# A change to a kernel

A Trainium2 kernel in Tile for eight cores. Each change is traced through the code before it is run; then its result is given, and at the end why.

## The inputs

From the reference program:

~~~python
D_MODEL = 1024
BATCH = 1
SEQ = 512
DEPTH = 1
N_META = 16
D_FF = 2816
RET_HEADS = 4
RET_DK = 256
RET_DV = 512
RET_CHUNK = 128
ATT_HEADS = 8
ATT_DH = 128
IDX_HEADS = 8
IDX_DH = 64
TOPK_MAX = 256
DSA_QBLOCK = 32
ROPE_THETA = 10000.0
EPS = 1e-6
RET_QK = RET_HEADS * RET_DK
RET_V = RET_HEADS * RET_DV
ATT_W = ATT_HEADS * ATT_DH
IDX_Q = IDX_HEADS * IDX_DH
IN_SPLITS = (RET_QK, RET_QK, RET_V, RET_V, ATT_W, ATT_W, ATT_W, IDX_Q, IDX_DH, IDX_HEADS, D_MODEL, D_MODEL)
D_IN = sum(IN_SPLITS)
kernel_name = 'hybrid_retention_dsa_macaron'
_drawn_inputs = setup_float32
def setup_float32(seed: int = 0) -> dict:
    key = jax.random.key(0)
    ks = jax.random.split(key, 16)
    f32 = jnp.float32
    def dense(k, fan_in, fan_out):
        return jax.random.normal(k, (DEPTH, fan_in, fan_out), f32) * fan_in ** -0.5
    def gain(k, shape):
        return 1.0 + 0.02 * jax.random.normal(k, shape, f32)
    return {
        'x': jax.random.normal(ks[0], (BATCH, SEQ, D_MODEL), f32),
        'meta_tokens': jax.random.normal(ks[1], (N_META, D_MODEL), f32),
        'ffn1_norm': gain(ks[2], (DEPTH, D_MODEL)),
        'ffn1_w_gate': dense(ks[3], D_MODEL, D_FF),
        'ffn1_w_up': dense(ks[4], D_MODEL, D_FF),
        'ffn1_w_down': dense(ks[5], D_FF, D_MODEL),
        'mix_norm': gain(ks[6], (DEPTH, D_MODEL)),
        'w_in': dense(ks[7], D_MODEL, D_IN),
        'w_ret_out': dense(ks[8], RET_V, D_MODEL),
        'w_att_out': dense(ks[9], ATT_W, D_MODEL),
        'w_mix_out': dense(ks[10], D_MODEL, D_MODEL),
        'ffn2_norm': gain(ks[11], (DEPTH, D_MODEL)),
        'ffn2_w_gate': dense(ks[12], D_MODEL, D_FF),
        'ffn2_w_up': dense(ks[13], D_MODEL, D_FF),
        'ffn2_w_down': dense(ks[14], D_FF, D_MODEL),
        'final_norm': gain(ks[15], (D_MODEL,)),
    }
def setup_float32(seed=0):
    import zlib
    import numpy as np
    out = dict(_drawn_inputs(seed))
    spreads = {}
    factors = {'ffn1_norm': 5.001, 'mix_norm': 3.563, 'ffn2_norm': 7.467, 'final_norm': 2.86}
    for name, (base, spread) in spreads.items():
        noise = np.random.default_rng([zlib.crc32(name.encode()), seed]).standard_normal(out[name].shape)
        drawn = base * np.exp(spread * noise) if base else spread * noise
        out[name] = __import__('jax').numpy.asarray(drawn.astype(out[name].dtype))
    for name, factor in factors.items():
        out[name] = (out[name] * factor).astype(out[name].dtype)
    return out
def setup_inputs():
    return {k: jnp.asarray(v).astype(jnp.bfloat16) for k, v in setup_float32(0).items()}
~~~

## The kernel

This version passes the check below. Parts that the changes do not touch are left out, as marked.

~~~python
import ml_dtypes
import numpy as np
import concourse.bass as bass
from concourse import mybir
from concourse.kernels.custom_comms import mesh
from concourse.kernels.custom_comms.operand import DstId, remote_transfer
from concourse.libnrt import PhysicalAddress, get_dma_mask_from_physical, logical_to_physical_core_id
BF = mybir.dt.bfloat16
HF = mybir.dt.float16
F32 = mybir.dt.float32
ALU = mybir.AluOpType
ACTF = mybir.ActivationFunctionType
AX = mybir.AxisListType
N_META = 16
SEQ = 512
T = SEQ + N_META
EPS = 1e-6
NEG = -1e30
HALVES = ((0, 256), (256, 272))
NT = (32, 34)
O_RQ, O_RK, O_RV, O_RG = 0, 1024, 2048, 4096
O_AQ, O_AK, O_AV = 6144, 7168, 8192
O_IQ, O_IK, O_IW, O_GR, O_GA = 9216, 9728, 9792, 9800, 10824
def input_shard_spec():
    c = ("core_a", "core_b", "hbm")
    return {
        "ffn1_w_gate": (None, None, c),
        "ffn1_w_up": (None, None, c),
        "ffn1_w_down": (None, c, None),
        "ffn2_w_gate": (None, None, c),
        "ffn2_w_up": (None, None, c),
        "ffn2_w_down": (None, c, None),
        "w_ret_out": (None, c, None),
    }
def _tables():
# ... lines 36 to 39 left out
    def rope(d, reps, pp):
        f = (10000.0 ** (-np.arange(0, d, 2, dtype=np.float64) / d)).astype(np.float32)
        ang = (f[:, None] * pp.astype(np.float32)[None, :]).astype(np.float64)
        return np.stack([np.tile(np.cos(ang), (reps, 1)), np.tile(np.sin(ang), (reps, 1))], 1)
# ... lines 44 to 79 left out
def kernel(tc, ins, outs):
    nc = tc.nc
    groups = [list(range(8))]
    tabs = {k: nc.inline_tensor(np.ascontiguousarray(v), name="tab_" + k) for k, v in _tables().items()}
# ... lines 84 to 86 left out
    def xchg(out, in_, stream, rearrange=None, repeat=None, sizes=None):
        mesh.tile_mesh_einops_device(
            tc, out, in_, rearrange=rearrange, repeat=repeat, sizes=sizes, replica_groups=groups, stream=stream
        )
# ... lines 91 to 111 left out
    ):
        def acc(shape, dt=F32, name="acc"):
            return PS.tile(shape, dt, name=name, tag="acc")
        def aux(shape, dt=F32, name="aux"):
            return PX.tile(shape, dt, name=name, tag="aux")
        def tf(shape, name):
            return TM.tile(shape, F32, name=name, tag="f", bufs=4)
        def th(shape, name, dt=HF):
            return TM.tile(shape, dt, name=name, tag="h", bufs=8)
        gate = [None]
        def raw(i):
            return getattr(i, "ins", i)
        def after(inst):
            gate[0] = raw(inst)
        def load(out, in_, eng=None):
            d = (eng or nc.sync).dma_start(out=out, in_=in_)
            if gate[0] is not None:
                tc.add_manual_dep(
                    raw(d),
                    gate[0].name,
                    mybir.DependencyInfo(mybir.DependencyClass.Sync, mybir.DependencyReason.DATA),
                    reason="pace the loads",
                )
                gate[0] = None
            return d
        mm = nc.tensor.matmul
        TT = nc.vector.tensor_tensor
        act_fn = nc.scalar.activation
        def table(name):
            nc.scalar.preload_act_table_set(name)
        LNEXP, SILU, ARS = "natural_log_exp_and_others", "silu_and_others", "abs_reciprocal_sqrt_and_small"
        bigA = S.tile([128, 2, 8, T], BF, name="bigA", tag="A")
        xT, xsq = bigA[:, 0], bigA[:, 1]
        bigB = S.tile([128, 2, 8 * T], HF, name="bigB", tag="B")
        part1 = bigB[:, 1]
        bigC = S.tile([128, 2, 8 * T], HF, name="bigC", tag="C")
        rcv1, u1 = bigC[:, 0], bigC[:, 1]
        bigD = S.tile([128, 2, 8 * T], HF, name="bigD", tag="D")
        u2 = bigD[:, 0]
        wiq = bigD[:, 1, 0:4096].bitcast(BF).rearrange("p (k f) -> p k f", k=8)
        act1 = S.tile([128, 3 * T], HF, name="act1", tag="act")
        def region(ap, hf, k=8):
            lo, n = HALVES[hf]
            return ap[:, k * lo : k * (lo + n)]
        def half(ap, hf, k=8):
            return region(ap, hf, k).rearrange("p (k t) -> p k t", k=k)
        def blocks(ap, hf):
            return region(ap, hf).rearrange("p (R k t) -> p R k t", R=8, k=8)
        with tc.manual_schedule(engines={mybir.EngineType.PE, mybir.EngineType.Activation, mybir.EngineType.SP}):
            nrm = S.tile([32, 128], BF, name="nrm")
            nc.gpsimd.dma_start(out=nrm[0:8, :], in_=ins["ffn1_norm"][0].rearrange("(k p) -> k p", p=128))
            trib = S.tile([128, 2, 128], BF, name="trib")
            nc.gpsimd.dma_start(out=trib[:], in_=tabs["trib"][:])
            wg1 = W.tile([128, 8, 352], BF, name="wg1", tag="wg")
            wu1 = W.tile([128, 8, 352], BF, name="wu1", tag="wu")
            wd1 = W.tile([128, 3, 1024], BF, name="wd1", tag="wd")
            for kk in range(4):
                nc.sync.dma_start_transpose(
                    out=xT[:, 2 * kk : 2 * kk + 2, 0:SEQ], in_=ins["x"][0][:, 256 * kk : 256 * kk + 256]
                )
            nc.sync.dma_start_transpose(out=xT[:, :, SEQ:T], in_=ins["meta_tokens"][:, :])
            wgr = ins["ffn1_w_gate"][0].rearrange("(k p) f -> p k f", p=128)
            wur = ins["ffn1_w_up"][0].rearrange("(k p) f -> p k f", p=128)
            for kk in range(4):
                eng = nc.sync if kk else nc.scalar
                load(wg1[:, 2 * kk : 2 * kk + 2, :], wgr[:, 2 * kk : 2 * kk + 2, :], eng)
                load(wu1[:, 2 * kk : 2 * kk + 2, :], wur[:, 2 * kk : 2 * kk + 2, :], eng)
            def load_down(wd, src):
                load(wd[:, 0:2, :], src[0:256, :].rearrange("(j p) d -> p j d", p=128))
                load(wd[32:128, 2, :], src[256:352, :])
            eyes = S.tile([128, 2, 128], HF, name="eyes")
            load(eyes[:], tabs["eyes"][:])
            for i, nm in enumerate(("mix_norm", "ffn2_norm", "final_norm")):
                v = ins[nm] if nm == "final_norm" else ins[nm][0]
                load(nrm[8 * i + 8 : 8 * i + 16, :], v.rearrange("(k p) -> k p", p=128))
            eye16, i4 = eyes[:, 0, :], eyes[:, 1, :]
            tri, eyeb = trib[:, 0, :], trib[:, 1, :]
            nc.gpsimd.memset(wd1[0:32, 2, :], 0.0)
            load_down(wd1, ins["ffn1_w_down"][0])
            win = ins["w_in"][0].rearrange("(k p) f -> p k f", p=128)
            def load_win(name, off, n, mul=None, div=1, tag=None):
                t = W.tile([128, 8, n], BF, name=name, tag=tag or name)
                idx = off if mul is None else (pid // div if div > 1 else pid) * mul + off
                load(t[:], win[:, :, bass.ds(idx, n)] if mul is not None else win[:, :, off : off + n])
                return t
            wik = W.tile([128, 8, 2, 64], BF, name="wik")
            load(wik[:, :, 0, :], win[:, :, O_IK : O_IK + 64])
            load(wik[:, :, 1, :], win[:, :, O_IK : O_IK + 64])
            rot = S.tile([128, 2, 128], HF, name="rot")
            load(rot[:], tabs["rot"][:])
            ctab = {
                "att": S.tile([128, 2, T], HF, name="c_att", tag="c_att"),
                "ret": S.tile([128, 2, T], BF, name="c_ret", tag="c_ret"),
            }
            cown = S.tile([128, 2, 64], HF, name="cown")
            load(cown[:], tabs["idx_own"][bass.ds(pid, 1)].rearrange("o p c t -> (o p) c t"))
            wak = load_win("wak", O_AK, 128, 128)
            load(ctab["att"][:], tabs["att"][:])
            wiw = load_win("wiw", O_IW, 8)
            load(wiq, win[:, :, O_IQ : O_IQ + 512])
            onesb = S.tile([128, 128], BF, name="onesb")
            nc.gpsimd.memset(onesb[:], 1.0)
            epst = S.tile([128, 1], F32, name="epst")
            nc.vector.memset(epst[:], EPS)
            gT = S.tile([128, 32], F32, name="gT")
            def gains(i):
                return gT[:, 8 * i : 8 * i + 8]
            def gain_b(i, n):
                return gains(i).unsqueeze(2).to_broadcast([128, 8, n])
            zb = S.tile([128, 512], BF, name="zb")
            nc.vector.memset(zb[:], 0.0)
            wps = aux([128, 512], name="warm")
            def warm(n):
                for _ in range(n):
                    mm(wps[:], lhsT=onesb[:], rhs=zb[:], start=True, stop=True, skip_group_check=True)
            warm(8)
            pg = aux([128, 8], BF)
            nc.tensor.transpose(pg[:], nrm[0:8, :], eyeb[0:8, 0:8])
            nc.vector.tensor_copy(out=gT[:, 0:8], in_=pg[:])
            def rsqrt_act(out, in_, scale):
                act_fn(out=out, in_=in_, func=ACTF.Abs_reciprocal_sqrt, scale=scale, bias=epst[0 : out.shape[0], :])
            table(ARS)
            for k in range(8):
                parts = (slice(0, SEQ),) if k < 6 else (slice(0, 256), slice(256, SEQ))
                for c in parts:
                    if k % 2 == 0:
                        act_fn(out=xsq[:, k, c], in_=xT[:, k, c], func=ACTF.Square)
                    else:
                        TT(out=xsq[:, k, c], in0=xT[:, k, c], in1=xT[:, k, c], op=ALU.mult)
            act_fn(out=xsq[:, :, SEQ:T], in_=xT[:, :, SEQ:T], func=ACTF.Square)
            r1 = S.tile([128, 1, T], HF, name="r1")
            def ss_norm(hf):
                lo, n = HALVES[hf]
                ps = acc([128, 272], name="ss1")
                for k in range(8):
                    mm(ps[:, 0:n], lhsT=onesb[:], rhs=xsq[:, k, lo : lo + n], start=k == 0, stop=k == 7)
                    if hf == 0 and k in (1, 3):
                        warm(1)
                rsqrt_act(r1[:, 0, lo : lo + n], ps[:, 0:n], 1.0 / 1024)
            ss_norm(0)
            warm(1)
            for k in range(8):
                nc.vector.scalar_tensor_tensor(
                    out=half(u1, 0)[:, k, :], in0=xT[:, k, 0:256], scalar=gT[:, k : k + 1], in1=r1[:, 0, 0:256],
                    op0=ALU.mult, op1=ALU.mult,
                )
            ss_norm(1)
            xgm = S.tile([128, 8, 16], F32, name="xgm")
            TT(out=xgm[:], in0=xT[:, :, SEQ:T], in1=gain_b(0, 16), op=ALU.mult)
            table(SILU)
            u1b = half(u1, 1)
            for k in range(8):
                nc.vector.scalar_tensor_tensor(
                    out=u1b[:, k, :].rearrange("p (S t) -> p S t", S=8)[:, :, 0:32],
                    in0=xT[:, k, 256:512].rearrange("p (S t) -> p S t", S=8), scalar=gT[:, k : k + 1],
                    in1=r1[:, 0, 256:512].rearrange("p (S t) -> p S t", S=8), op0=ALU.mult, op1=ALU.mult,
                )
            for j in range(2):
                TT(
                    out=u1b[:].rearrange("p k (S t) -> p k S t", S=8)[:, :, :, 32 + j],
                    in0=xgm[:].rearrange("p k (S t) -> p k S t", S=8)[:, :, :, j],
                    in1=r1[:, :, SEQ:T].rearrange("p o (S t) -> p o S t", S=8)[:, :, :, j].to_broadcast([128, 8, 8]),
                    op=ALU.mult,
                )
            xown = S.tile([128, 8 * 66], BF, name="xown")
            xo = [xown[:, 0:256].rearrange("p (k t) -> p k t", k=8), xown[:, 256:528].rearrange("p (k t) -> p k t", k=8)]
            nc.vector.tensor_copy(out=xo[0], in_=xT[:, :, bass.ds(pidv * 32, 32)])
            nc.vector.tensor_copy(out=xo[1][:, :, 0:32], in_=xT[:, :, bass.ds(pidv * 32 + 256, 32)])
            nc.vector.tensor_copy(out=xo[1][:, :, 32:34], in_=xT[:, :, bass.ds(pidv * 2 + SEQ, 2)])
            fcols = ((0, 128), (128, 128), (224, 128))
            def gate_up(hf, j, u, wg, wu, dst, n, dt, mid=None):
                f0, fn = fcols[j]
                pp = []
                for w in (wg, wu):
                    a = acc([128, 272], name="gu")
                    for k in range(8):
                        last = mm(a[:, 0:n], lhsT=w[:, k, f0 : f0 + fn], rhs=u(k), start=k == 0, stop=k == 7)
                    pp.append(a)
                    if mid is not None:
                        mid()
                        mid = None
                s = th([128, 272], "gs", dt)
                act_fn(out=s[:, 0:n], in_=pp[0][:, 0:n], func=ACTF.Silu)
                TT(out=dst[:, j, :], in0=s[:, 0:n], in1=pp[1][:, 0:n], op=ALU.mult)
                return last
            def down(ds, wd, act, dst, n, scale):
                for d in ds:
                    a = acc([128, 272], name="dn")
                    for j in range(3):
                        mm(a[:, 0:n], lhsT=wd[:, j, d * 128 : d * 128 + 128], rhs=act[:, j, :], start=j == 0, stop=j == 2)
                    src = a[:, 0:n].rearrange("p (S t) -> p S t", S=8)
                    if d % 2 == 0:
                        last = nc.scalar.mul(out=dst[:, :, d, :], in_=src, mul=scale)
                    else:
                        last = nc.vector.tensor_scalar(out=dst[:, :, d, :], in0=src, scalar1=scale, scalar2=None, op0=ALU.mult)
                return last
            def gu1(hf, j, mid=None):
                n = HALVES[hf][1]
                return gate_up(hf, j, lambda k: half(u1, hf)[:, k, :], wg1, wu1, half(act1[:], hf, 3), n, HF, mid)
            def down1(hf, ds):
                return down(ds, wd1, half(act1[:], hf, 3), blocks(part1, hf), HALVES[hf][1], 0.5)
            def e1(hf):
                xchg(
                    region(rcv1, hf).rearrange("p (R f) -> p R f", R=8), region(part1, hf).rearrange("p (S f) -> p S f", S=8),
                    f"e1{hf}", rearrange="R p S f -> S p R f",
                )
            h1own = S.tile([128, 8, 64], F32, name="h1own")
            uown = S.tile([128, 8, 2, 64], HF, name="uown", tag="uown")
            u2o = S.tile([128, 8 * 66], HF, name="u2o")
            def reduce1(hf):
                n = 8 * NT[hf]
                hp = acc([128, 8, NT[hf]], name="hp")
                flat = hp[:].rearrange("p k t -> p (k t)")
                mm(flat, lhsT=eyeb, rhs=xo[hf].rearrange("p k t -> p (k t)"), start=True, stop=False)
                rv = region(rcv1, hf).rearrange("p (R f) -> p R f", R=8)
                for r in range(8):
                    last = mm(flat, lhsT=eye16, rhs=rv[:, r, :], start=False, stop=r == 7)
                hsq = th([128, 8, NT[hf]], "hsq", BF)
                act_fn(out=hsq[:], in_=hp[:], func=ACTF.Square)
                hg = tf([128, 8, NT[hf]], "hg")
                TT(out=hg[:], in0=hp[:], in1=gain_b(1, NT[hf]), op=ALU.mult)
                return hp, hsq, hg, last
            def finish1(hf, st):
# ... lines 335 to 337 left out
                for k in range(8):
                    mm(ps[:, 0:nt], lhsT=onesb[:], rhs=hsq[:, k, :], start=k == 0, stop=k == 7)
                r2 = TM.tile([128, 1, 34], F32, name="r2", tag="r2", bufs=2)
                rsqrt_act(r2[:, 0, 0:nt], ps[:, 0:nt], 1.0 / 1024)
                uo = u2o[:, 0:256] if hf == 0 else u2o[:, 256:528]
                o = uo.rearrange("p (k t) -> p k t", k=8)
                TT(out=o, in0=hg[:], in1=r2[:, :, 0:nt].to_broadcast([128, 8, nt]), op=ALU.mult)
                xchg(region(u2, hf).rearrange("p (R f) -> p R f", R=8), uo, f"e2{hf}", repeat="R p f -> S p R f")
                for b in range(2):
                    nc.vector.tensor_copy(out=uown[:, :, b, hf * 32 : hf * 32 + 32], in_=o[:, :, 0:32])
                nc.scalar.copy(out=h1own[:, :, hf * 32 : hf * 32 + 32], in_=hp[:, :, 0:32])
            gua = [[acc([128, 256], name="gua") for _ in range(2)] for _ in range(3)]
            for k in range(8):
                for j, (f0, fn) in enumerate(fcols):
                    for w, a in zip((wg1, wu1), gua[j]):
                        mm(a[:], lhsT=w[:, k, f0 : f0 + fn], rhs=half(u1, 0)[:, k, :], start=k == 0, stop=k == 7)
            for j in range(3):
                gs = th([128, 272], "gs")
                act_fn(out=gs[:, 0:256], in_=gua[j][0][:], func=ACTF.Silu)
                TT(out=half(act1[:], 0, 3)[:, j, :], in0=gs[:, 0:256], in1=gua[j][1][:], op=ALU.mult)
            pg2 = aux([128, 32], BF)
            nc.tensor.transpose(pg2[:], nrm[:], eyeb[0:32, 0:32])
            nc.vector.tensor_copy(out=gT[:, 8:32], in_=pg2[:, 8:32])
            wao = S.tile([128, 8, 1024], BF, name="wao", tag="A")
            def load4(w, nm, qs):
                for q in qs:
                    sl = slice(2 * q, 2 * q + 2)
                    load(w[:, sl, :], ins[nm][0].rearrange("(k p) d -> p k d", p=128)[:, sl, :])
            after(gu1(1, 0))
            load4(wao, "w_att_out", range(2))
            down1(0, range(8))
            e1(0)
            m1 = gu1(1, 1)
            after(m1)
            wv = W.tile([128, 8, 384], BF, name="wv")
            load(wv[:, :, 0:256], win[:, :, bass.ds(pid * 256 + O_RV, 256)])
            load(wv[:, :, 256:384], win[:, :, bass.ds(pid * 128 + O_AV, 128)])
            waq = load_win("waq", O_AQ, 128, 128)
            gu1(1, 2)
            table(ARS)
            st0 = reduce1(0)
            down1(1, range(2))
# ... lines 380 to 382 left out
            def u2c(hf, k, meta=False):
                v = blocks(u2, hf)[:, :, k, :]
                return v if meta or hf == 0 else v[:, :, 0:32]
            pend = []
            def flush():
                q = pend[:]
                pend.clear()
                for f in q:
                    f()
            def proj(w, hf, meta=False, name="pj"):
                a = acc([128, 272], name=name)
                n = 272 if meta and hf else 256
                for k in range(8):
                    last = mm(a[:, 0:n], lhsT=w(k), rhs=u2c(hf, k, meta), start=k == 0, stop=k == 7)
                proj.last = last
                flush()
                return a[:, 0:n]
            def tabv(ap, hf, meta):
                if hf == 0:
                    return ap[:, 0:256].rearrange("p (R t) -> p R t", R=8)
                v = ap[:, 256:528].rearrange("p (R t) -> p R t", R=8)
                return v if meta else v[:, :, 0:32]
            def b3(ap):
                return ap.rearrange("p (R t) -> p R t", R=8)
            def evac16(a):
                n = a.shape[1]
                x = th([128, 272], "x16")
                nc.scalar.copy(out=x[:, 0:n], in_=a)
                return x[:, 0:n]
            def rope_rot(out, x16, cos, sin, ridx, mout=None):
                n = x16.shape[1]
                def go():
                    p = aux([128, 272], name="rotp")
                    mm(p[:, 0:n], lhsT=rot[:, ridx, :], rhs=x16, start=True, stop=True)
                    t1, t2 = th([128, 272], "rt1"), th([128, 272], "rt2")
                    TT(out=b3(t1[:, 0:n]), in0=b3(x16), in1=cos, op=ALU.mult)
                    TT(out=b3(t2[:, 0:n]), in0=b3(p[:, 0:n]), in1=sin, op=ALU.mult)
                    if mout is None:
                        TT(out=out, in0=t1[:, 0:n], in1=t2[:, 0:n], op=ALU.add)
                    else:
                        for o, sl in ((out, slice(0, 32)), (mout, slice(32, 34))):
                            TT(out=b3(o), in0=b3(t1[:, 0:n])[:, :, sl], in1=b3(t2[:, 0:n])[:, :, sl], op=ALU.add)
                pend.append(go)
            ikown = S.tile([128, 64], HF, name="ikown")
            ikall = S.tile([128, 8, 64], HF, name="ikall", tag="ikT")
            kv = S.tile([128, 512 + 656], HF, name="kv", tag="kv")
            nc.gpsimd.memset(kv[:, 1040:1168], 0.0)
            aqT = S.tile([128, SEQ], HF, name="aqT")
            vR = S.tile([128, 4, 256], BF, name="vR")
            vRm = S.tile([16, 256], BF, name="vRm")
            def do_ak(hf):
                a = proj(lambda k: wak[:, k, :], hf, meta=True)
                ct = ctab["att"]
                o = 512 * hf
                rope_rot(
                    kv[:, o : o + 256], evac16(a), tabv(ct[:, 0, :], hf, True), tabv(ct[:, 1, :], hf, True), 0,
                    mout=kv[:, 768:784] if hf else None,
                )
# ... lines 441 to 455 left out
            uns = {}
            def do_v(hf, mid=None):
                un = uns[hf] if hf in uns else natural(hf)
                for t in range(2):
# ... lines 460 to 475 left out
            def do_aq(hf):
                a = proj(lambda k: waq[:, k, :], hf)
                ct = ctab["att"]
                lo = HALVES[hf][0]
                rope_rot(aqT[:, lo : lo + 256], evac16(a), tabv(ct[:, 0, :], hf, False), tabv(ct[:, 1, :], hf, False), 0)
            qkb = S.tile([128, 2, 2, T], BF, name="qkb", tag="c_idx")
            qk = qkb[:, 0]
            def do_rqk(w, dst, hf, meta):
                lo = HALVES[hf][0]
                xx = []
# ... lines 486 to 504 left out
            rgT = S.tile([128, 2, SEQ], BF, name="rgT", tag="rgT")
            gt = S.tile([128, 2, SEQ], BF, name="gt")
            def do_rg(hf):
                lo = HALVES[hf][0]
                for m in range(2):
                    a = proj(lambda k: wrg[:, k, m * 128 : m * 128 + 128], hf)
                    act_fn(out=rgT[:, m, lo : lo + 256], in_=a, func=ACTF.Silu)
            def do_gates(hf):
                lo = HALVES[hf][0]
                for m in range(2):
                    a = proj(lambda k: wgt[:, k, m, :], hf)
                    act_fn(out=gt[:, m, lo : lo + 256], in_=a, func=ACTF.Tanh, scale=0.5)
            kvall = S.tile([128, 8 * 1168], HF, name="kvall", tag="C")
            kvh = [kvall[:, 0:4096].rearrange("p (R f) -> p R f", R=8), kvall[:, 4096:9344].rearrange("p (R f) -> p R f", R=8)]
            qown = S.tile([128, 8, 2, 32], HF, name="qown")
            gown = S.tile([128, 8, 4, 32], BF, name="gown")
            iqT = S.tile([128, 4, 2, 64], HF, name="iqT")
            nc.gpsimd.memset(iqT[:], 0.0)
            dgw = S.tile([128, 4, 128], HF, name="dgw", tag="dgw")
            iqs = {}
            def iq_a():
# ... lines 526 to 536 left out
                wsel = S.tile([128, 4], F32, name="wsel")
# ... lines 538 to 560 left out
            def score_pair(m, sms_):
                sm = acc([128, SEQ], name="sm")
                mm(sm[:], lhsT=iqT[:, m, :, :].rearrange("p b t -> p (b t)"), rhs=ikall[:].rearrange("p R (h t) -> p h R t", h=2), start=True, stop=True)
                rl = th([128, SEQ], "rl")
                act_fn(out=rl[:], in_=sm[:], func=ACTF.Relu)
                sms_.append(rl)
            def combine(m, rl):
                if m == 0:
                    sc[0] = acc([128, SEQ], name="sc")
                mm(sc[0][:], lhsT=dgw[:, m, :], rhs=rl[:], start=m == 0, stop=m == 3)
            msk = S.tile([128, SEQ], F32, name="msk")
            def topk():
                sfull = S.tile([128, SEQ], F32, name="sfull", tag="sfull")
                TT(out=sfull[:], in0=sc[0][:], in1=mask[:], op=ALU.add)
                wk = [S.tile([128, 256], F32, name=f"wk{i}") for i in range(2)]
                nc.vector.tensor_copy(out=wk[0][0:64, :], in_=sfull[0:64, 0:256])
                nc.vector.tensor_copy(out=wk[0][64:128, :], in_=sfull[64:128, 256:512])
                tops = S.tile([128, 16, 8], F32, name="tops")
# ... lines 579 to 583 left out
                tb = S.tile([64, 128], F32, name="tb")
                nc.vector.tensor_copy(out=tb[:], in_=tops[64:128, :, :].rearrange("p a b -> p (a b)"))
                thr = S.tile([128, 1], F32, name="thr")
                tmx = S.tile([64, 128], F32, name="tmx")
# ... lines 588 to 595 left out
            mask = S.tile([128, SEQ], F32, name="mask", tag="mask")
            load(mask[:], tabs["mask"][bass.ds(pid, 1)].rearrange("o p k -> (o p) k"))
            wqk = W.tile([128, 8, 256], BF, name="wqk", tag="wg")
# ... lines 599 to 610 left out
            wgt = W.tile([128, 8, 2, 128], BF, name="wgt")
            load(wgt[:, :, 0, :], win[:, :, bass.ds(pid * 128 + O_GR, 128)])
            load(wgt[:, :, 1, :], win[:, :, bass.ds(pid * 128 + O_GA, 128)])
            kdec = S.tile([128, 5], F32, name="kdec")
            load(kdec[:], tabs["kdec"][bass.ds(pid // 2, 1)].rearrange("o p c -> (o p) c"))
            tdec = S.tile([64, 8], F32, name="tdec")
            load(tdec[:], tabs["tdec"][bass.ds(pid, 1)].rearrange("o p c -> (o p) c"))
            wro = W.tile([128, 2, 1024], BF, name="wro", tag="wd")
            load(wro[:], ins["w_ret_out"][0].rearrange("(j p) d -> p j d", p=128))
            load4(wao, "w_att_out", range(2, 4))
            wmx = S.tile([128, 8, 1024], BF, name="wmx", tag="B")
            wg2 = W.tile([128, 8, 352], BF, name="wg2", tag="wg")
            wu2 = W.tile([128, 8, 352], BF, name="wu2", tag="wu")
# ... lines 624 to 651 left out
            sTm = S.tile([16, SEQ], BF, name="sTm")
            yg = S.tile([128, 2, 4, 8, 16], BF, name="yg", tag="yg")
            ysq = S.tile([128, 2, 4, 8, 16], BF, name="ysq", tag="ysq")
            part5 = S.tile([128, 4, 1024], BF, name="part5", tag="P")
            rcv5 = S.tile([64, 8, 1024], BF, name="rcv5", tag="D")
            slot = (pidt % 2, 1 - pidt % 2)
            def kq(o, m, lo, hi):
                return qkb[:, bass.ds(slot[o], 1), m, lo:hi].rearrange("p o t -> p (o t)")
            def ret_scores():
                for jt in range(4):
# ... lines 662 to 665 left out
                    st = S.tile([128, SEQ - q0], BF, name=f"sT{jt}")
# ... lines 667 to 673 left out
            def ret_y(m):
                y = acc([128, SEQ], name="yret")
                for jt in range(4):
                    mm(y[:, jt * 128 : SEQ], lhsT=vR[:, jt, m * 128 : m * 128 + 128], rhs=sT[jt][:], start=jt == 0, stop=False)
                mm(y[:], lhsT=vRm[:, m * 128 : m * 128 + 128], rhs=sTm[:], start=False, stop=True)
                perm = lambda ap, h: ap[:, 256 * h : 256 * h + 256].rearrange("p (S j a) -> p S j a", S=8, j=2)
                operm = lambda ap, h: ap[:, m, 2 * h : 2 * h + 2].rearrange("p j S a -> p S j a")
                yc = th([128, SEQ], "yc", BF)
                nc.scalar.copy(out=yc[:], in_=y[:])
                for h in range(2):
                    act_fn(out=operm(ysq, h), in_=perm(y[:], h), func=ACTF.Square)
                    TT(out=operm(yg, h), in0=perm(yc[:], h), in1=perm(rgT[:, m, :], h), op=ALU.mult)
            s5 = S.tile([128, 4, 1], F32, name="s5")
            r5 = S.tile([64, 8, 1], F32, name="r5")
            def ret_sums():
                ps5 = aux([128, 4], name="ps5")
                for i in range(4):
                    for m in range(2):
                        mm(
                            ps5[:, i : i + 1], lhsT=ysq[:, m, i].rearrange("p S a -> p (S a)"), rhs=onesb[:, 0:1],
                            start=m == 0, stop=m == 1, skip_group_check=True,
                        )
                nc.vector.tensor_copy(out=s5[:, :, 0], in_=ps5[:])
                xchg(r5[:], s5[:], "s5", rearrange="R (S a) i d -> S (i a) R d", sizes=dict(S=8, a=16))
            def ret_out(i, dve):
                for h in range(2):
                    a = acc([128, 512], name="ro")
                    for m in range(2):
                        mm(
                            a[:], lhsT=yg[:, m, i].rearrange("p S a -> p (S a)"), rhs=wro[:, m, h * 512 : h * 512 + 512],
                            start=m == 0, stop=m == 1,
                        )
                    if dve[h]:
                        nc.vector.tensor_copy(out=part5[:, i, h * 512 : h * 512 + 512], in_=a[:])
                    else:
                        nc.scalar.copy(out=part5[:, i, h * 512 : h * 512 + 512], in_=a[:])
            def ret_send():
                xchg(rcv5[:], part5[:], "r5", rearrange="R (S a) i d -> S (i a) R d", sizes=dict(S=8, a=16))
            def q_of(h):
                return qown[:, h, :, :].rearrange("p h t -> p (h t)")
            sc_att = 128.0 ** -0.5
            mx = S.tile([128, 4], F32, name="mx")
            nmx = S.tile([128, 4], F32, name="nmx")
            rsum = S.tile([128, 4], F32, name="rsum")
            rinv = S.tile([128, 4], F32, name="rinv")
# ... lines 719 to 736 left out
            def att_exp(m):
                pe = th([128, T], "pe")
                act_fn(
                    out=pe[:], in_=sms[m][:], func=ACTF.Exp, scale=sc_att, bias=nmx[:, m : m + 1],
                    accum_out=rsum[:, m : m + 1],
                )
                nc.vector.reciprocal(out=rinv[:, m : m + 1], in_=rsum[:, m : m + 1])
                dg = TM.tile([128, 128], HF, name="dg", tag="dg", bufs=4)
                nc.vector.tensor_scalar(out=dg[:], in0=eye16, scalar1=rinv[:, m : m + 1], scalar2=None, op0=ALU.mult)
                pes.append(pe)
                dgs.append(dg)
            def att_pt(m):
# ... lines 749 to 759 left out
                ptms = TM.tile([16, 128], HF, name="ptms", tag="ptms", bufs=4)
# ... lines 761 to 779 left out
            sst = S.tile([64, 4], F32, name="sst")
            rst = S.tile([64, 4, 1], F32, name="rst")
            dr = S.tile([64, 4, 64], BF, name="dr")
            pyx = {}
            ya = S.tile([128, 8, 64], BF, name="ya", tag="dgw")
            mg1 = S.tile([128, 8, 64], F32, name="mg1", tag="c_ret")
            mg2 = S.tile([128, 8, 64], F32, name="mg2", tag="sfull")
            mg = S.tile([128, 8, 64], BF, name="mg", tag="ikT")
            def ret_norm():
                r5v = r5[:].rearrange("p (h b) o -> p h (b o)", b=2)
                TT(out=sst[:], in0=r5v[:, :, 0], in1=r5v[:, :, 1], op=ALU.add)
                TT(out=sst[:], in0=sst[:], in1=tdec[:, 4:8], op=ALU.mult)
                t = S.tile([64, 4], F32, name="lnt")
                act_fn(out=t[:], in_=sst[:], func=ACTF.Ln, bias=epst[0:64, :])
                act_fn(out=rst[:, :, 0], in_=t[:], func=ACTF.Exp, scale=-0.5)
                TT(out=rst[:, :, 0], in0=rst[:, :, 0], in1=tdec[:, 0:4], op=ALU.mult)
                TT(
                    out=dr[:], in0=eyeb[0:64, 0:64].unsqueeze(1).to_broadcast([64, 4, 64]),
                    in1=rst[:].to_broadcast([64, 4, 64]), op=ALU.mult,
                )
            def ret_sum():
                pyx["r"] = [acc([128, 4, 64], name="pyr") for _ in range(2)]
                for d in range(8):
                    for r in range(8):
                        mm(
                            pyx["r"][d // 4][:, d % 4, :], lhsT=rcv5[:, r, d * 128 : d * 128 + 128], rhs=dr[:, r // 2, :],
                            start=r == 0, stop=r == 7, skip_group_check=True,
                        )
            def att_out(m):
                nc.vector.tensor_copy(out=ya[:, 2 * m : 2 * m + 2, :], in_=pyy[0][:, 2 * m : 2 * m + 2, :])
                def go():
                    if m == 0:
                        pyx["a"] = acc([128, 8, 64], name="pya")
                    for k in (2 * m, 2 * m + 1):
                        for d in range(8):
                            mm(
                                pyx["a"][:, d, :], lhsT=wao[:, k, d * 128 : d * 128 + 128], rhs=ya[:, k, :],
                                start=k == 0 and d == 0, stop=k == 7, skip_group_check=True,
                            )
                return go
# ... lines 820 to 836 left out
            sms = [S.tile([128, T], F32, name=f"sms{i}", tag=("c_idx", "c_att", "uown", "kT")[i]) for i in range(4)]
            for m in range(4):
                nc.scalar.copy(out=sms[m][:, SEQ:T], in_=pmeta[:, m, :])
            m0 = S.tile([128, 4], F32, name="m0")
# ... lines 841 to 855 left out
            wd2 = W.tile([128, 3, 1024], BF, name="wd2", tag="wd")
# ... lines 857 to 898 left out
            PIECES = ((0, 16), (32, 32), (16, 16))
            h2 = S.tile([128, 8, 64], F32, name="h2", tag="rgT")
            sizes = [64 * n for _, n in PIECES]
            u3 = [S.tile([128, f], BF, name=f"u3_{i}", tag=t) for i, (f, t) in enumerate(zip(sizes, ("r1", "P", "qT")))]
            act2 = S.tile([128, 3 * 512], BF, name="act2", tag="act")
            part7 = [S.tile([128, f], BF, name=f"part7_{i}", tag=t) for i, (f, t) in enumerate(zip(sizes, ("yg", "C", "ysq")))]
            rcv7 = [S.tile([128, f], BF, name=f"rcv7_{i}", tag=t) for i, (f, t) in enumerate(zip(sizes, ("c_ret", "A", "sfull")))]
            base = [0, 16, 48]
            def piece(ap, i, per):
                b, n = base[i], PIECES[i][1]
                return ap[:, per * b : per * (b + n)]
            def send_u3(i):
# ... lines 911 to 923 left out
                r3 = TM.tile([128, 1, n], F32, name="r3", tag="r2", bufs=2)
                rsqrt_act(r3[:, 0, :], ps3[:], 1.0 / 1024)
                u3o = TM.tile([128, 8, n], BF, name="u3o", tag="u3o", bufs=3)
                TT(out=u3o[:], in0=h2g[:], in1=r3[:].to_broadcast([128, 8, n]), op=ALU.mult)
                xchg(
                    u3[i][:].rearrange("p (R f) -> p R f", R=8), u3o[:].rearrange("p k t -> p (k t)"), f"u3{i}",
                    repeat="R p f -> S p R f",
                )
            for i in range(3):
                send_u3(i)
            table(SILU)
            warm(2)
            def gu2(i, j):
                n = PIECES[i][1]
                v = u3[i][:].rearrange("p (R k t) -> p R k t", R=8, k=8)
                a = piece(act2[:], i, 24).rearrange("p (j t) -> p j t", j=3)
                return gate_up(i, j, lambda k: v[:, :, k, :], wg2, wu2, a, 8 * n, BF)
            def down2(i, ds):
                n = PIECES[i][1]
                a = piece(act2[:], i, 24).rearrange("p (j t) -> p j t", j=3)
                return down(ds, wd2, a, part7[i][:].rearrange("p (S k t) -> p S k t", S=8, k=8), 8 * n, 1.0)
            def e7(i):
                r = lambda ap: ap.rearrange("p (S f) -> p S f", S=8)
                xchg(r(rcv7[i][:]), r(part7[i][:]), f"e7{i}", rearrange="R p S f -> S p R f")
            def reduce2(i):
                o, n = PIECES[i]
                sl = slice(o, o + n)
                z = acc([128, 8, n], name="z")
                rv = rcv7[i][:].rearrange("p (R f) -> p R f", R=8)
                for r in range(8):
# ... lines 954 to 961 left out
            def finish2(i, st):
# ... lines 963 to 967 left out
                rz = TM.tile([128, 1, n], F32, name="rz", tag="r2", bufs=2)
# ... lines 969 to 975 left out
            def send_y(i, yb):
# ... lines 977 to 983 left out
                yo = TM.tile([4 * n, 256], BF, name="yo", tag="yo", bufs=2)
                send_y.last = nc.vector.tensor_copy(out=yo[:], in_=yt[:])
                yall = S.tile([4 * n, 8, 256], BF, name=f"yall{i}")
                xchg(yall[:], yo[:], f"y8{i}", repeat="R p f -> S p R f")
                return yall
            def store(i, yall):
                o, n = PIECES[i]
                ov = outs[0][0].rearrange("(h R t) (j d) -> h R (t j) d", h=2, R=8, j=4)[o // 32]
                a = 4 * (o % 32)
                load(ov[:, a : a + 4 * n, :].rearrange("R q d -> q R d"), yall[:])
# ... lines 994 to 1023 left out
~~~

## The check

Each version is built for the chip and then run in the instruction-level simulator with its race detector on. The run must end, and the outputs must be finite and agree with the reference within bounds. A version can fail by a data race, a semaphore race, a deadlock, NaN or inf, wrong values, a read of memory that it has not written, or a refusal by the build. The simulator fills memory that was never written with NaN and refuses most reads of bytes that still belong to an earlier tile. Tile gives a tile its slot at its first write; tiles of one tag take their slots in the order in which the code first writes them, while other ready work may be reordered; a deadlock over slots is found when the kernel is built.

## Change 1, to the kernel above

~~~diff
--- before.py
+++ after.py
@@ -145,7 +145,7 @@
         bigB = S.tile([128, 2, 8 * T], HF, name="bigB", tag="B")
         part1 = bigB[:, 1]
         bigC = S.tile([128, 2, 8 * T], HF, name="bigC", tag="C")
-        rcv1, u1 = bigC[:, 0], bigC[:, 1]
+        rcv1, u1 = bigC[:, 0], bigC[:, 1].bitcast(BF)
         bigD = S.tile([128, 2, 8 * T], HF, name="bigD", tag="D")
         u2 = bigD[:, 0]
         wiq = bigD[:, 1, 0:4096].bitcast(BF).rearrange("p (k f) -> p k f", k=8)
@@ -159,23 +159,24 @@
             return region(ap, hf).rearrange("p (R k t) -> p R k t", R=8, k=8)
         with tc.manual_schedule(engines={mybir.EngineType.PE, mybir.EngineType.Activation, mybir.EngineType.SP}):
             nrm = S.tile([32, 128], BF, name="nrm")
-            nc.gpsimd.dma_start(out=nrm[0:8, :], in_=ins["ffn1_norm"][0].rearrange("(k p) -> k p", p=128))
+            nc.sync.dma_start(out=nrm[0:8, :], in_=ins["ffn1_norm"][0].rearrange("(k p) -> k p", p=128))
             trib = S.tile([128, 2, 128], BF, name="trib")
-            nc.gpsimd.dma_start(out=trib[:], in_=tabs["trib"][:])
+            nc.scalar.dma_start(out=trib[:], in_=tabs["trib"][:])
             wg1 = W.tile([128, 8, 352], BF, name="wg1", tag="wg")
             wu1 = W.tile([128, 8, 352], BF, name="wu1", tag="wu")
             wd1 = W.tile([128, 3, 1024], BF, name="wd1", tag="wd")
+            wgr = ins["ffn1_w_gate"][0].rearrange("(k p) f -> p k f", p=128)
+            wur = ins["ffn1_w_up"][0].rearrange("(k p) f -> p k f", p=128)
+            def load_gu(kk, eng):
+                load(wg1[:, 2 * kk : 2 * kk + 2, :], wgr[:, 2 * kk : 2 * kk + 2, :], eng)
+                load(wu1[:, 2 * kk : 2 * kk + 2, :], wur[:, 2 * kk : 2 * kk + 2, :], eng)
             for kk in range(4):
                 nc.sync.dma_start_transpose(
                     out=xT[:, 2 * kk : 2 * kk + 2, 0:SEQ], in_=ins["x"][0][:, 256 * kk : 256 * kk + 256]
                 )
             nc.sync.dma_start_transpose(out=xT[:, :, SEQ:T], in_=ins["meta_tokens"][:, :])
-            wgr = ins["ffn1_w_gate"][0].rearrange("(k p) f -> p k f", p=128)
-            wur = ins["ffn1_w_up"][0].rearrange("(k p) f -> p k f", p=128)
             for kk in range(4):
-                eng = nc.sync if kk else nc.scalar
-                load(wg1[:, 2 * kk : 2 * kk + 2, :], wgr[:, 2 * kk : 2 * kk + 2, :], eng)
-                load(wu1[:, 2 * kk : 2 * kk + 2, :], wur[:, 2 * kk : 2 * kk + 2, :], eng)
+                load_gu(kk, nc.sync if kk > 1 else nc.scalar)
             def load_down(wd, src):
                 load(wd[:, 0:2, :], src[0:256, :].rearrange("(j p) d -> p j d", p=128))
                 load(wd[32:128, 2, :], src[256:352, :])
@@ -231,69 +232,59 @@
             def rsqrt_act(out, in_, scale):
                 act_fn(out=out, in_=in_, func=ACTF.Abs_reciprocal_sqrt, scale=scale, bias=epst[0 : out.shape[0], :])
             table(ARS)
-            for k in range(8):
-                parts = (slice(0, SEQ),) if k < 6 else (slice(0, 256), slice(256, SEQ))
-                for c in parts:
-                    if k % 2 == 0:
-                        act_fn(out=xsq[:, k, c], in_=xT[:, k, c], func=ACTF.Square)
-                    else:
-                        TT(out=xsq[:, k, c], in0=xT[:, k, c], in1=xT[:, k, c], op=ALU.mult)
-            act_fn(out=xsq[:, :, SEQ:T], in_=xT[:, :, SEQ:T], func=ACTF.Square)
-            r1 = S.tile([128, 1, T], HF, name="r1")
-            def ss_norm(hf):
-                lo, n = HALVES[hf]
-                ps = acc([128, 272], name="ss1")
-                for k in range(8):
-                    mm(ps[:, 0:n], lhsT=onesb[:], rhs=xsq[:, k, lo : lo + n], start=k == 0, stop=k == 7)
-                    if hf == 0 and k in (1, 3):
-                        warm(1)
-                rsqrt_act(r1[:, 0, lo : lo + n], ps[:, 0:n], 1.0 / 1024)
-            ss_norm(0)
-            warm(1)
-            for k in range(8):
-                nc.vector.scalar_tensor_tensor(
-                    out=half(u1, 0)[:, k, :], in0=xT[:, k, 0:256], scalar=gT[:, k : k + 1], in1=r1[:, 0, 0:256],
-                    op0=ALU.mult, op1=ALU.mult,
-                )
-            ss_norm(1)
-            xgm = S.tile([128, 8, 16], F32, name="xgm")
-            TT(out=xgm[:], in0=xT[:, :, SEQ:T], in1=gain_b(0, 16), op=ALU.mult)
-            table(SILU)
             u1b = half(u1, 1)
             for k in range(8):
-                nc.vector.scalar_tensor_tensor(
+                g = gT[:, k : k + 1]
+                nc.vector.tensor_scalar(out=half(u1, 0)[:, k, :], in0=xT[:, k, 0:256], scalar1=g, scalar2=None, op0=ALU.mult)
+                nc.vector.tensor_scalar(
                     out=u1b[:, k, :].rearrange("p (S t) -> p S t", S=8)[:, :, 0:32],
-                    in0=xT[:, k, 256:512].rearrange("p (S t) -> p S t", S=8), scalar=gT[:, k : k + 1],
-                    in1=r1[:, 0, 256:512].rearrange("p (S t) -> p S t", S=8), op0=ALU.mult, op1=ALU.mult,
-                )
+                    in0=xT[:, k, 256:512].rearrange("p (S t) -> p S t", S=8), scalar1=g, scalar2=None, op0=ALU.mult,
+                )
+                if k < 7:
+                    act_fn(out=xsq[:, k, 0:SEQ], in_=xT[:, k, 0:SEQ], func=ACTF.Square)
+                else:
+                    TT(out=xsq[:, k, 0:SEQ], in0=xT[:, k, 0:SEQ], in1=xT[:, k, 0:SEQ], op=ALU.mult)
+            act_fn(out=xsq[:, :, SEQ:T], in_=xT[:, :, SEQ:T], func=ACTF.Square)
             for j in range(2):
                 TT(
                     out=u1b[:].rearrange("p k (S t) -> p k S t", S=8)[:, :, :, 32 + j],
-                    in0=xgm[:].rearrange("p k (S t) -> p k S t", S=8)[:, :, :, j],
-                    in1=r1[:, :, SEQ:T].rearrange("p o (S t) -> p o S t", S=8)[:, :, :, j].to_broadcast([128, 8, 8]),
-                    op=ALU.mult,
-                )
+                    in0=xT[:, :, SEQ:T].rearrange("p k (S t) -> p k S t", S=8)[:, :, :, j], in1=gain_b(0, 8), op=ALU.mult,
+                )
+            r1 = S.tile([128, T], HF, name="r1")
+            r1b = r1[:, 256:T].rearrange("p (S t) -> p S t", S=8)
+            ss1 = [aux([128, 272], name=f"ss1{hf}") for hf in range(2)]
+            def ss_mm(k):
+                for hf, (lo, n) in enumerate(HALVES):
+                    mm(ss1[hf][:, 0:n], lhsT=onesb[:], rhs=xsq[:, k, lo : lo + n], start=k == 0, stop=k == 7)
             xown = S.tile([128, 8 * 66], BF, name="xown")
             xo = [xown[:, 0:256].rearrange("p (k t) -> p k t", k=8), xown[:, 256:528].rearrange("p (k t) -> p k t", k=8)]
             nc.vector.tensor_copy(out=xo[0], in_=xT[:, :, bass.ds(pidv * 32, 32)])
             nc.vector.tensor_copy(out=xo[1][:, :, 0:32], in_=xT[:, :, bass.ds(pidv * 32 + 256, 32)])
             nc.vector.tensor_copy(out=xo[1][:, :, 32:34], in_=xT[:, :, bass.ds(pidv * 2 + SEQ, 2)])
             fcols = ((0, 128), (128, 128), (224, 128))
-            def gate_up(hf, j, u, wg, wu, dst, n, dt, mid=None):
+            def gate_up(j, u, wg, wu, n, post, first=acc):
                 f0, fn = fcols[j]
                 pp = []
                 for w in (wg, wu):
-                    a = acc([128, 272], name="gu")
+                    a = first([128, 272], name="gu")
+                    first = acc
                     for k in range(8):
                         last = mm(a[:, 0:n], lhsT=w[:, k, f0 : f0 + fn], rhs=u(k), start=k == 0, stop=k == 7)
                     pp.append(a)
-                    if mid is not None:
-                        mid()
-                        mid = None
+                post(pp[0][:, 0:n], pp[1][:, 0:n])
+                return last
+            def swiglu(g, u, dst, dt):
                 s = th([128, 272], "gs", dt)
-                act_fn(out=s[:, 0:n], in_=pp[0][:, 0:n], func=ACTF.Silu)
-                TT(out=dst[:, j, :], in0=s[:, 0:n], in1=pp[1][:, 0:n], op=ALU.mult)
-                return last
+                n = g.shape[1]
+                act_fn(out=s[:, 0:n], in_=g, func=ACTF.Silu)
+                TT(out=dst, in0=s[:, 0:n], in1=u, op=ALU.mult)
+            def swiglu1(g, u, dst, r):
+                t, s = th([128, 272], "gr"), th([128, 272], "gs")
+                n = g.shape[1]
+                TT(out=t[:, 0:n], in0=g, in1=r, op=ALU.mult)
+                act_fn(out=s[:, 0:n], in_=t[:, 0:n], func=ACTF.Silu)
+                TT(out=s[:, 0:n], in0=s[:, 0:n], in1=r, op=ALU.mult)
+                TT(out=dst, in0=s[:, 0:n], in1=u, op=ALU.mult)
             def down(ds, wd, act, dst, n, scale):
                 for d in ds:
                     a = acc([128, 272], name="dn")
@@ -305,9 +296,11 @@
                     else:
                         last = nc.vector.tensor_scalar(out=dst[:, :, d, :], in0=src, scalar1=scale, scalar2=None, op0=ALU.mult)
                 return last
-            def gu1(hf, j, mid=None):
-                n = HALVES[hf][1]
-                return gate_up(hf, j, lambda k: half(u1, hf)[:, k, :], wg1, wu1, half(act1[:], hf, 3), n, HF, mid)
+            def gu1(j, first=acc):
+                dst = half(act1[:], 1, 3)[:, j, :]
+                return gate_up(
+                    j, lambda k: u1b[:, k, :], wg1, wu1, 272, lambda g, u: swiglu1(g, u, dst, r1[:, 256:T]), first
+                )
             def down1(hf, ds):
                 return down(ds, wd1, half(act1[:], hf, 3), blocks(part1, hf), HALVES[hf][1], 0.5)
             def e1(hf):
@@ -351,10 +344,15 @@
                 for j, (f0, fn) in enumerate(fcols):
                     for w, a in zip((wg1, wu1), gua[j]):
                         mm(a[:], lhsT=w[:, k, f0 : f0 + fn], rhs=half(u1, 0)[:, k, :], start=k == 0, stop=k == 7)
+                if k % 2:
+                    ss_mm(k - 1)
+                    ss_mm(k)
+            rsqrt_act(r1[:, 0:256], ss1[0][:, 0:256], 1.0 / 1024)
+            rsqrt_act(r1b[:, :, 0:32], ss1[1][:, 0:256].rearrange("p (S t) -> p S t", S=8), 1.0 / 1024)
+            rsqrt_act(r1b[:, :, 32:34], ss1[1][:, 256:272].rearrange("p (S t) -> p S t", S=8), 1.0 / 1024)
+            table(SILU)
             for j in range(3):
-                gs = th([128, 272], "gs")
-                act_fn(out=gs[:, 0:256], in_=gua[j][0][:], func=ACTF.Silu)
-                TT(out=half(act1[:], 0, 3)[:, j, :], in0=gs[:, 0:256], in1=gua[j][1][:], op=ALU.mult)
+                swiglu1(gua[j][0][:], gua[j][1][:], half(act1[:], 0, 3)[:, j, :], r1[:, 0:256])
             pg2 = aux([128, 32], BF)
             nc.tensor.transpose(pg2[:], nrm[:], eyeb[0:32, 0:32])
             nc.vector.tensor_copy(out=gT[:, 8:32], in_=pg2[:, 8:32])
@@ -363,17 +361,17 @@
                 for q in qs:
                     sl = slice(2 * q, 2 * q + 2)
                     load(w[:, sl, :], ins[nm][0].rearrange("(k p) d -> p k d", p=128)[:, sl, :])
-            after(gu1(1, 0))
+            after(gu1(0, aux))
             load4(wao, "w_att_out", range(2))
             down1(0, range(8))
             e1(0)
-            m1 = gu1(1, 1)
+            m1 = gu1(1)
             after(m1)
             wv = W.tile([128, 8, 384], BF, name="wv")
             load(wv[:, :, 0:256], win[:, :, bass.ds(pid * 256 + O_RV, 256)])
             load(wv[:, :, 256:384], win[:, :, bass.ds(pid * 128 + O_AV, 128)])
             waq = load_win("waq", O_AQ, 128, 128)
-            gu1(1, 2)
+            gu1(2)
             table(ARS)
             st0 = reduce1(0)
             down1(1, range(2))
@@ -937,7 +935,7 @@
                 n = PIECES[i][1]
                 v = u3[i][:].rearrange("p (R k t) -> p R k t", R=8, k=8)
                 a = piece(act2[:], i, 24).rearrange("p (j t) -> p j t", j=3)
-                return gate_up(i, j, lambda k: v[:, :, k, :], wg2, wu2, a, 8 * n, BF)
+                return gate_up(j, lambda k: v[:, :, k, :], wg2, wu2, 8 * n, lambda g, u: swiglu(g, u, a[:, j, :], BF))
             def down2(i, ds):
                 n = PIECES[i][1]
                 a = piece(act2[:], i, 24).rearrange("p (j t) -> p j t", j=3)
~~~

### Trace

1. Hunks, in order.
   - `u1` becomes a BF16 view of the same `bigC[:, 1]` bytes.
   - `nrm[0:8]` moves to the SP queue and `trib` to the Activation queue. The `wg1`/`wu1` loads move into `load_gu`; pieces 0 and 1 go to Activation.
   - The norm block changes: `u1` = x·gain, squares reordered, `ss_norm` and the block's three `warm(1)` calls gone, `xgm` gone. `r1` becomes `[128, T]`, and `ss1` is two tiles of tag `aux`, each of one PSUM bank.
   - `gate_up` loses `hf`, `dst`, `dt` and `mid`, and gains `post` and `first`. `swiglu` and `swiglu1` are new and use tag `h`.
   - `gu1(j, first)` serves half 1 only.
   - The `gua` loop gains `ss_mm` pairs, three `rsqrt_act` calls and `table(SILU)`.
   - The calls become `gu1(0, aux)`, `gu1(1)`, `gu1(2)`. `gu2` passes `gate_up` a lambda that calls `swiglu`.

2. Is the BF16 view of `u1` legal and complete? HF and BF are both two bytes, so `8 * T` = 4224 elements stay. `half(u1, 0)` covers 0..2047 and `half(u1, 1)` covers 2048..4223. For each k the two `tensor_scalar` calls write 256 columns and 8 blocks of 32 columns. The `j` loop writes columns 32 and 33 of each block of 34. Every byte is written before `u1b[:, k, :]` is read, and the matmul has BF16 on both sides. Closed.

3. Does gain arrive first? `gT[:, 0:8]` is written by `tensor_copy(out=gT[:, 0:8], in_=pg[:])`, above the first `tensor_scalar`; `pg` needs `nrm` and `trib`, both loaded under the same names. Plain loads are legal on SP and Activation; the transposes all stay on `nc.sync`, one stream. The page "DMA: Bandwidth & Descriptors" of the Trainium skill makes concurrent transposes from two streams the danger; only one exists here.

4. Is the column order of `r1` right? `xsq` is in token order. `ss1[0]` holds tokens 0..255. `ss1[1][:, 0:256]` holds tokens 256..511, written to `r1b[:, :, 0:32]`. Its columns 256..271 hold the 16 meta tokens, written to `r1b[:, :, 32:34]`. `u1b` orders S and t the same way: at S=0, t=33 both hold meta token 1, and at S=7, t=32 both hold meta token 14. Shapes agree: `[128, 8, 32]` and `[128, 8, 2]`.

5. Is the algebra right? Gate g and up u are linear in x·gain, so true values are g·r and u·r. `swiglu1` forms t = g·r, s = silu(t), s·r, then times u. That equals silu(g·r)·(u·r). Each `TT` takes at most one PSUM operand: g with SBUF `r`, then s with u. FP16 range is ample, since normalised values are a few tens. Closed.

6. Squares and accumulation: `ss_mm(k - 1)`, `ss_mm(k)` run for k = 1, 3, 5, 7, hence 0..7 in order, `start` at 0 and `stop` at 7. The two halves sit in two tiles, so two banks, and a `start` in one does not clear the other's bits. k = 7 is squared on VectorE, the rest on ScalarE, the meta columns in one call. All precede their readers.

7. How many PSUM banks are there for `aux`? The pool declarations are left out. `gua` is six `acc` tiles, and its loop has k outermost, so all six are open from k = 0 to k = 7: `acc` needs six slots. The Trainium skill's PSUM page gives 8 banks per partition, and a PSUM tile is padded to a bank. That leaves at most two for `aux`.

8. Which `aux` tiles are live when `ss1` is first written? Order of first writes: `wps` (in `warm(8)`), `pg`, `ss1[0]`, `ss1[1]`. `pg` is freed after its `tensor_copy`. Is `wps` free? `warm` writes it with `mm(wps[:], ...)`. The three `warm(1)` calls of the old norm block are removed, which might suggest that its life ends at `warm(8)`. But far below, after `for i in range(3): send_u3(i)`, stands `table(SILU)` and `warm(2)`. A tile is released only after all its accessors, so by the printed lines `wps` holds its slot until that `warm(2)`.

9. Did the previous version live with this? There `ss1` came from `acc`, one tile per `ss_norm` call, and printed `aux` uses such as `pg`, `pg2` and `rotp` can each take and return the one remaining slot. So nothing printed needed two `aux` slots beside `wps`.

10. Now the new loop, by hand. `wps` holds slot 0. `pg` holds slot 1, then returns it. At k = 1, `ss_mm(0)` with hf = 0 writes `ss1[0]`: slot 1. Then hf = 1 writes `ss1[1]`: no slot is free. `ss1[0]` is released only after `rsqrt_act(r1[:, 0:256], ss1[0]...)`, which needs the `stop` matmul of k = 7, later on PE. `wps` is released after `warm(2)`, much later on PE. PE lies under `manual_schedule`, so its order is the code's: the hf = 1 matmul of k = 0 stands before both. It waits on instructions behind itself: a cycle.

11. Could something free the slot? A rebinding `wps = aux(...)` among the left-out lines (857 to 898, for example) would end the first tile's life at `warm(8)`; no printed line does so. Then `ss1` would take both slots and return them after the three `rsqrt_act` calls, before `pg2` and `gu1(0, aux)`, and that order would close.

12. Remaining places. `th` has 8 slots and each `swiglu1` takes two, which VectorE and ScalarE return. `gu1(0, aux)` takes `aux` for the gate and `acc` for the up half; `first = acc` follows. `gu2` writes `a[:, j, :]` as before. `r1` keeps tag `r1`; `u3_0` reuses it only after its last reader. Table order is ARS for the three rsqrt calls, then SILU, then `table(ARS)` before `reduce1`.

13. Weighing: values, layouts and operand rules hold in every printed place. The one fault is slot life: at most two `aux` slots, `wps` kept by the late `warm(2)`, and two `ss1` tiles open together on an in-order PE. The build should find this cycle on every schedule, before any value is computed. The doubt is the left-out pool sizes and a possible unseen rebinding of `wps`. Forecast: a deadlock over the `aux` slots.

Verdict before the run: it deadlocks (chance of passing: 36 in 100).

### Result

The version deadlocked.

~~~text
concourse.bass_interp.DeadlockException: Deadlock detected!
Tile kvall_538 (needed by I-651, InstRemoteDMABroadcastHostgenTriggerAnt from custom_comms/mesh.py::135) is waiting for a slot of tag 'C' of pool 's' (bufs=1); all of that tag's slots are held by bigC_117.
Tile ss11_214 (needed by I-241, InstMatmult from kernel.py::258) is waiting for a slot of tag 'aux' of pool 'psx' (bufs=2); all of that tag's slots are held by ss10_213, warm_172.
If the tiles on a line above must be live at the same time, raise bufs= for their tag or give some of them another tag.
Core 0, ins I-242, InstMatmult from kernel.py::258 deadlocked waiting for instruction I-241, InstMatmult from kernel.py::258 to start in instruction I-242
Core 0, ins I-243, InstMatmult from kernel.py::258 deadlocked waiting for instruction I-242, InstMatmult from kernel.py::258 to start in instruction I-243
Core 0, ins I-244, InstMatmult from kernel.py::346 deadlocked waiting for instruction I-243, InstMatmult from kernel.py::258 to start in instruction I-244
Core 0, ins I-245, InstMatmult from kernel.py::346 deadlocked waiting for instruction I-244, InstMatmult from kernel.py::346 to start in instruction I-245
Core 0, ins I-246, InstMatmult from kernel.py::346 deadlocked waiting for instruction I-245, InstMatmult from kernel.py::346 to start in instruction I-246
Core 0, ins I-250, InstMatmult from kernel.py::346 deadlocked waiting for instruction I-249, InstMatmult from kernels/tile_own_9
~~~

## Trying a fix

Step 10 of the trace already found this fault: I-241 writes `ss11_214`, while `ss10_213` and `warm_172` hold both slots of `aux` (bufs=2). The `bigC_117` line follows from the stall. The message is cut at its end. The repair removes one slot request.

~~~diff
--- before.py
+++ after.py
@@ -253,5 +253,5 @@
             r1 = S.tile([128, T], HF, name="r1")
             r1b = r1[:, 256:T].rearrange("p (S t) -> p S t", S=8)
-            ss1 = [aux([128, 272], name=f"ss1{hf}") for hf in range(2)]
+            ss1 = [aux([128, 272], name="ss10"), wps]
             def ss_mm(k):
                 for hf, (lo, n) in enumerate(HALVES):
~~~

Half 1 now sums in `wps`, whose 512 columns hold the 272 needed. `warm(8)` precedes it and `warm(2)` follows both reading `rsqrt_act` calls, so no warm matmul enters the sum. The two halves keep separate banks. `ss1[0]` takes the other slot, then `pg2` and the gate of `gu1(0, aux)` use it in turn. A later slot cycle in left-out lines, or rounding from the BF16 `u1`, remains the main risk; neither looks likely. Chance of passing: 85 in 100.

The patched version gave wrong values.

~~~text
AssertionError: relative error 2.442441e-02 > 2e-2
assert 0.024424410241822146 < 0.02
~~~

### A second try, on top of the first

The run shows the first fault gone: the build closed and values were compared. A second fault now shows, 0.0244 against a bound of 0.02, likely of rounding. The token order, the two `start`/`stop` groups and the product silu(g·r)·r·u hold when recounted, so no column is misplaced. The change turned `u1` from HF to BF16. BF16 keeps 8 significant bits and HF 11, so rounding x·gain errs by up to 2^-9 against 2^-12 to 2^-11. The product of two BF16 inputs does not fit BF16, and all of FFN1 reads it; its result feeds the residual, the projections and the `topk` scores, where a near tie can flip. A repair has to keep HF here. Deferring r does not need BF16: the gain is near 5, so x·gain stays near tens. The roundings of `t` and `s` are HF already.

~~~diff
--- before.py
+++ after.py
@@ -146,5 +146,5 @@
         part1 = bigB[:, 1]
         bigC = S.tile([128, 2, 8 * T], HF, name="bigC", tag="C")
-        rcv1, u1 = bigC[:, 0], bigC[:, 1].bitcast(BF)
+        rcv1, u1 = bigC[:, 0], bigC[:, 1]
         bigD = S.tile([128, 2, 8 * T], HF, name="bigD", tag="D")
         u2 = bigD[:, 0]
~~~

The version before the change ran the same matmuls with HF `u1` against BF weights, so dtype pairing and bytes are known to work. Slots and instruction order do not move. The deferred scaling adds HF roundings in `t` and in `s` times r, each well below the BF16 one removed. The risk is that the passing version lay close to 0.02, or that a near tie in `topk` still flips. Chance of passing: 80 in 100.

The patched version passed the check.

Each edit was tested by its own run: with the first the deadlock was gone, and with the second the values passed. Together they cure both faults, though the patched version was not run on a chip. The BF16 view is given up, and `wps` still keeps a slot until `warm(2)`, so one slot serves `ss1[0]`, `pg2` and the gate. The second try says "errs by up to 2^-9" of BF16; with 8 significant bits the bound is 2^-8. That the fault was of rounding, only "likely" there, is borne out by the pass. The passing run prints no error, so its margin to 0.02 is not known.

## Why change 1 failed

A tile holds its slot until its last accessor, because its release depends on all its accessors; the rule is Tile's. Before the change `ss_norm` took its sums from `acc`, one tile per call, so in the printed lines `wps` beside one passing `aux` tile was enough. The change opened two `ss1` tiles beside `wps` in a tag of two slots, and the matmul that waited for the third stood in PE order before everything that could free one.

The second fault has another rule: a matmul accumulates in fp32, but its operands carry the rounding of the dtype they are stored in, and no later fp32 step takes that back. HF and BF16 have the same size, so a view of the same bytes can be legal and complete and still cost three significant bits of every value written through it. The old kernel was protected by an HF `u1`.

On a chip. The build stops while the instructions are being ordered, so no program exists and nothing reaches a chip.

The trace in hindsight. The forecast of a deadlock over `aux` was right. Step 8 decided it, by tying `wps` to the late `warm(2)`, and step 10 ran the loop to the matmul that the message reports. The bufs=2 confirms step 7's "at most two", which was counted from the six `gua` tiles and the 8 banks, and `warm_172` among the holders settles step 11's doubt, an unseen rebinding of `wps`.

Step 13 goes too far with "The one fault is slot life" and with values that "hold in every printed place". Step 2 asked whether the BF16 view of `u1` was legal and complete, and step 5 whether the algebra and the range were right; neither weighed precision. The deadlock hid this until the first try, which ended at 0.0244 against 0.02. The patched version, with `u1` in HF again, passed.

To carry over. When a change moves tiles to another tag, list every tile of that tag still to be accessed later in the code, including a helper's tile allocated once and written again far below, and count them against the tag's slots. When a change alters a dtype, even to one of equal size, check the significant bits as well as the bytes and the range: a deadlock can hide the error in the values.
